# Fused normalised projections, attention, gated Fourier token mixing and output projection

A Trainium2 kernel in Tile, and a series of changes to it. Each change is traced through the code, then its result is given.

`phase_a` walks the token tiles through a slot plan: it normalises, projects and rotates them, stores q, k, v and the gates in DRAM tiles, and folds the tokens for the Fourier transform. One of its later slots already loads part of the keys into `K0`, which takes over the single slot of tag "k" from `room`. `phase_b` first computes score maxima with `grp`, `meta` and `red`, then streams score and value matmuls per head, while `f_step` works through `flist`: Fourier matmuls, `gather`, `trans` and `mix`. Each float32 operand of the mixing is split into two float16 halves and multiplied by `mm3`. Tile derives the semaphores and slot releases from the order in which the code touches each tile.

## The inputs

The reference program's inputs, by name, type and shape:

~~~text
x: float32 [1, 4096, 1024]
meta_tokens: float32 [16, 1024]
norm_g: float32 [1, 1024]
w_in: float32 [1, 1024, 2304]
w_fmix: float32 [1, 8, 64, 64]
b_fmix: float32 [1, 8, 64]
q_norm_g: float32 [1, 64]
k_norm_g: float32 [1, 64]
w_out: float32 [1, 1024, 1024]
final_g: float32 [1024]
~~~

## The kernel

This version passes the check below. Parts that the changes do not touch are left out, as marked.

~~~python
from contextlib import ExitStack
import numpy as np
import concourse.bass as bass
import concourse.tile as tile
from concourse import mybir
from concourse.masks import make_identity
F32 = mybir.dt.float32
F16 = mybir.dt.float16
BF16 = mybir.dt.bfloat16
I32 = mybir.dt.int32
AF = mybir.ActivationFunctionType
ALU = mybir.AluOpType
AX = mybir.AxisListType
PSUM = bass.MemoryType.PSUM
DRAM = bass.MemoryType.DRAM
P = 128
D = 1024
ND = 8
NTOK = 4096
NMETA = 16
L = NTOK + NMETA
NT = 32
HD = 64
NH = 8
NC_, NS_ = 264, 248
HALF = L // 2
QUART = L // 4
NM = 1024
NTAIL = QUART + 1 - NM
WS = 64.0
EPS = 1e-6
NW = 1792
QB = 512
NQB = NTOK // QB
FNORM = float(1.0 / np.sqrt(np.float64(L) * HD))
def emit(tc, a):
    nc = tc.nc
    V, S, T, G = nc.vector, nc.scalar, nc.tensor, nc.gpsimd
    dma = nc.sync.dma_start
    top = ExitStack()
    with top:
        top.enter_context(tc.manual_schedule())
        def pool(st, name, bufs=1, space=None):
            kw = {} if space is None else {"space": space}
            return st.enter_context(tc.tile_pool(name=name, bufs=bufs, **kw))
        dr = pool(top, "dr", 1, DRAM)
        q_d = dr.tile([NT, P, NH, P], F16, name="q_d")
        k_d = dr.tile([NT + 1, P, 4, P], F16, name="k_d")
        v_d = dr.tile([NT + 1, P, 2, 129], F16, name="v_d")
        fg_d = dr.tile([NTOK, 512], F32, name="fg_d")
        ag_d = dr.tile([NTOK, 512], F32, name="ag_d")
        mf_d = dr.tile([NTOK, 512], F32, name="mf_d")
        r_d = dr.tile([1, L + 1], F32, name="r_d")
        acs_d = dr.tile([2, P, 9, 2, 512], F16, name="acs_d")
        ge_d = dr.tile([4, P, 512], F32, name="ge_d")
        wo_d = dr.tile([2, P, ND, D], F16, name="wo_d")
        cst = pool(top, "cst")
        id32 = cst.tile([P, P], F32, name="id32")
        make_identity(nc, id32)
        id16 = cst.tile([P, P], F16, name="id16")
        V.tensor_copy(id16, id32)
        def mm3(out, lh, ll, rh, rl, first, last, skip=False):
            T.matmul(out, lh, rh, start=first, stop=False, skip_group_check=skip)
            T.matmul(out, lh, rl, start=False, stop=False, skip_group_check=skip)
            T.matmul(out, ll, rh, start=False, stop=last, skip_group_check=skip)
        sh1, sh2 = pool(top, "sh1"), pool(top, "sh2", 2)
        acs = {}
        def acs_load(ty):
            t = sh1.tile([P, 9, 2, 512], F16, tag="w", name="acs")
            dma(t[:, 0:8], acs_d[ty, :, 0:8])
            dma(t[:, 8, 0], acs_d[ty, :, 8, 0])
            acs[ty] = t
        cts = []
        def ct_load(u):
            ct = sh2.tile([P, 2, 18, P], F16, tag="c", name="ct")
            if u < 5:
                dma(ct, a["ce"][u])
            else:
                dma(ct[:, :, 0:17], a["cdo"][u - 5])
            cts.append(ct)
        kk = []
        def k_load(runs):
            if not kk:
                kk.append(sh1.tile([P, NT + 1, 2, P], F16, tag="k", name="K0"))
                nc.gpsimd.memset(kk[0][:, NT, :, NMETA:], 0.0)
            for t0, t1 in runs:
                n = P if t1 <= NT else NMETA
                dma(kk[0][:, t0:t1, :, :n], k_d[t0:t1, :, 0:2, :n].rearrange("t p a c->p t a c"))
# ... lines 89 to 93 left out
def phase_a(tc, a, pool, mm3, id16, id32, sc):
    nc = tc.nc
    V, S, T, G = nc.vector, nc.scalar, nc.tensor, nc.gpsimd
# ... lines 97 to 107 left out
    with ExitStack() as st:
# ... lines 109 to 115 left out
        wh = wp.tile([P, ND, NW], F16, name="wh")
        wl = wp.tile([P, ND, NW], F16, name="wl")
        wcs = ld["sh1"].tile([P, 2, ND, 512], F16, tag="w", name="wcs")
        wc = [wcs[:, i, :, 0:NC_] for i in range(2)]
        wsn = [wcs[:, i, :, NC_:] for i in range(2)]
        g64 = wp.tile([P, ND], F32, name="g64")
        gt = wp.tile([P, 2, 2, HD], F32, name="gt")
        rall = wp.tile([P, NT + 1], F32, name="rall")
        rw = wp.tile([P, NT + 1], F32, name="rw")
        dch = wp.tile([P, P], F32, name="dch")
        ksb = [wp.tile([P, 2, 2, 2, HD], F16, name=f"ks{i}") for i in range(2)]
        vsb = [wp.tile([P, 2, 129], F16, name=f"vst{i}") for i in range(3)]
        def rsqrt(y, x, tag):
            t = sm.tile(list(x.shape), F32, tag=tag, name=tag)
# ... lines 130 to 137 left out
        room = ld["sh1"].tile([P, 4, D], F32, tag="k", name="room")
        turn = [0]
        def big():
            turn[0] = (turn[0] + 1) % 4
            return room[:, turn[0]]
        late = []
        def store(dst, src):
            if late[:1] == [None]:
                dma(dst, src)
            else:
                late.append((dst, src))
        sums = {}
        def stat(t, ss, c):
            n = P if t < NT else NMETA
            xn = sums.pop(t)
            S.activation(xn[:n], xn[:n], AF.Square, accum_out=ss[:n, c:c + 1])
        def stat_load(t):
            n = P if t < NT else NMETA
            xn = big()
            dma(xn[:n], a["x"][t * P:(t + 1) * P] if t < NT else a["meta"])
            sums[t] = xn
        def stat_end(ts, ss):
            c0, c1 = pos[ts[0]], pos[ts[-1]] + 1
            V.tensor_scalar(out=ss, in0=ss, scalar1=1.0 / D, scalar2=EPS, op0=ALU.mult, op1=ALU.add)
            rsqrt(rall[:, c0:c1], ss, f"rt{c1 - c0}")
            V.tensor_scalar(out=rw[:, c0:c1], in0=rall[:, c0:c1], scalar1=1.0 / WS, scalar2=None, op0=ALU.mult)
        def stat_store(ts):
            c0, m = pos[ts[0]], len(ts)
            ps = pt.tile([P, 512], F32, tag="pt", name="pr")
            T.transpose(ps[:m, :P], rall[:, c0:c0 + m], id32)
            row = w1.tile([8, P], F32, tag="row", name="row")
# ... lines 169 to 176 left out
        def weff_load(c):
            wts[c] = big()
            dma(wts[c], a["wft"][c])
        def weff(c, hf):
            wt = wts[c]
            ps = pf.tile([P, 512], F32, tag="pf", name="pw")
# ... lines 183 to 185 left out
            tmp = w2.tile([P, 4, P], F32, tag="sq", name="wtmp")
# ... lines 187 to 199 left out
        def wload(c0, c1, i):
            w, k = c1 - c0, D // (c1 - c0)
            wt = big().rearrange("p (e c)->p e c", c=w)
            for e in range(0, k, 2):
                r0 = (i * k + e) * P
                dma(wt[:, e:e + 2], a["wr"][r0:r0 + 2 * P, c0:c1].rearrange("(e p) c->p e c", p=P))
            wts[c0, i] = wt
        def wsplit(c0, c1, i):
            k = D // (c1 - c0)
            wt = wts.pop((c0, i))
            for e in range(k):
                d = i * k + e
                S.activation(wh[:, d, c0:c1], wt[:, e], AF.Copy, scale=g64[:, d:d + 1])
                V.scalar_tensor_tensor(out=wl[:, d, c0:c1], in0=wt[:, e], scalar=g64[:, d:d + 1],
                                       in1=wh[:, d, c0:c1], op0=ALU.mult, op1=ALU.subtract)
        xs = {}
        def xload(t):
            n = P if t < NT else NMETA
            xt = w2.tile([P, ND, P], F32, tag="xt", name="xt")
            dma(xt[:, :, :n], a["xt"][t] if t < NT else a["mt"])
            cs = w2.tile([P, 2, HD], F32, tag="cs", name="cs")
            dma(cs[:n], a["rope"][t, :n])
            xs[t] = [n, xt, cs]
        def xsplit(t):
            n, xt, cs = xs[t]
            xh = w2.tile([P, ND, P], F16, tag="xh", name="xh")
            xl = w2.tile([P, ND, P], F16, tag="xl", name="xl")
            S.activation(xh[:, :, :n], xt[:, :, :n], AF.Copy)
            G.tensor_tensor(out=xl[:, :, :n], in0=xt[:, :, :n], in1=xh[:, :, :n], op=ALU.subtract)
            tab = w2.tile([P, 2, 2, HD], F32, tag="tab", name="tab")
            G.tensor_tensor(out=tab[:n], in0=gt[:n], in1=cs[:n].unsqueeze(1).broadcast_to([n, 2, 2, HD]),
                            op=ALU.mult)
            xs[t] = [n, xh, xl, tab]
        def proj(t, c0, c1):
            n, xh, xl, _ = xs[t]
            ps = pp.tile([P, 512], F32, tag="pp", name="ps")
# ... lines 236 to 254 left out
        def tile_kv(t):
            n = xs[t][0]
            rt = rw[:n, pos[t]:pos[t] + 1]
            if t < NT:
                z = live[t] = {k: w2.tile([P, 10, HD], F32, tag=k, name=k) for k in ("sq", "t1", "t2")}
            else:
                z = live[t] = {k: wp.tile([P, 2, HD], F32, name=k + "m") for k in ("sq", "t1", "t2")}
# ... lines 262 to 265 left out
            vs = w2.tile([P, 2, HD], F32, tag="vs", name="vs")
# ... lines 267 to 272 left out
        def tile_q(t):
            n = xs[t][0]
            qp = proj(t, 256, 768).rearrange("p (h c)->p h c", c=HD)
            S.activation(live[t]["sq"][:n, 0:8], qp, AF.Square, scale=rw[:n, pos[t]:pos[t] + 1])
            rot(t, qp, 0, 8, 0)
        def tile_norm(t):
            n, z = xs[t][0], live[t]
            h0 = 0 if t < NT else 8
            ssq = sm.tile([P, 10], F32, tag="ssq", name="ssq")
            rq = sm.tile([P, 10], F32, tag="rq", name="rq")
# ... lines 283 to 292 left out
        def tile_gate(t, c0, dst):
            ps = proj(t, c0, c0 + 512)
            go = w2.tile([P, 512], F32, tag=f"g{c0}", name=f"g{c0}")
            S.activation(go, ps, AF.Silu, scale=rw[:, pos[t]:pos[t] + 1])
            adma(dst[t * P:(t + 1) * P], go)
        def tile_stack(t):
            n, qn, ks = xs[t][0], live[t]["t1"], ksb[pos[t] % 2]
            kn = qn[:n, 8 - live[t]["o"]:]
            if t < NT:
                qs = live[t]["qs"] = w2.tile([P, NH, 2, HD], F16, tag="qs", name="qs")
# ... lines 303 to 307 left out
        def tile_tr(t):
            n, ks = xs.pop(t)[0], ksb[pos[t] % 2]
            z = live.pop(t)
            kt = pt.tile([P, 8, P], F16, tag="pt", name="kt")
            for i in range(4):
                T.transpose(kt[:, i, :n], ks[:n, i // 2, i % 2].rearrange("p a b->p (a b)"), id16[:n, :n])
            ko = w2.tile([P, 4, P], F16, tag="ko", name="ko")
            V.tensor_copy(ko[:, :, :n], kt[:, 0:4, :n])
            store(k_d[t, :, :, :n], ko[:, :, :n])
            if t < NT:
                qt = pt.tile([P, 8, P], F16, tag="pt", name="qt")
                for h in range(NH):
                    T.transpose(qt[:, (h % 2) * 4 + h // 2], z["qs"][:, h].rearrange("p a b->p (a b)"), id16)
                qo = w2.tile([P, NH, P], F16, tag="qo", name="qo")
# ... lines 322 to 324 left out
        def first(i):
            return i * P + (0 if i < 4 else 5) if i < 8 else 4 * P
        def fold_load(i, k):
            n = P if i < 8 else NTAIL
            if k == 0:
                fst["rb", i] = w1.tile([P, 4, P], F32, tag="rb", name="rb")
# ... lines 331 to 335 left out
            sg = ld["sh2"].tile([P, 2, ND, P], F32, tag="c", name="sg")
            dma(sg[:, :, :, :n], a["fx"][i, k] if i < 8 else a["ft"][k])
            fst["sg", i, k] = sg
        def fold_scale(i, k, e):
            n = P if i < 8 else NTAIL
            sg = fst["sg", i, k]
            rr = fst["rb", i][:, 2 * k + e, :n]
            if e == (0 if 4 <= i < 8 else 1):
                rr = rr[:, ::-1]
            G.tensor_tensor(out=sg[:, e, :, :n], in0=sg[:, e, :, :n],
                            in1=rr.unsqueeze(1).broadcast_to([P, ND, n]), op=ALU.mult)
        def fold_add(i, k):
            n = P if i < 8 else NTAIL
            sg = fst["sg", i, k]
            p = w1.tile([P, ND, P], F32, tag="pq", name="pq")
            V.tensor_tensor(out=p[:, :, :n], in0=sg[:, 0, :, :n], in1=sg[:, 1, :, :n], op=ALU.add)
            V.tensor_tensor(out=sg[:, 0, :, :n], in0=sg[:, 0, :, :n], in1=sg[:, 1, :, :n], op=ALU.subtract)
            fst["pd", i, k] = (p, sg[:, 0])
        def fold_hi(i, k, x):
            h = w2.tile([P, ND, P], F16, tag=f"fh{x}", name=f"fh{x}")
            fst["h", i, k, x] = h
            S.activation(h, fst["pd", i, k][x], AF.Copy)
        def fold_lo(i, k, x):
            l = w2.tile([P, ND, P], F16, tag=f"fl{x}", name=f"fl{x}")
            fst["l", i, k, x] = l
            (V if x else G).tensor_tensor(out=l, in0=fst["pd", i, k][x], in1=fst["h", i, k, x], op=ALU.subtract)
        def even_load(i):
            fst["ge", i] = w1.tile([P, 512], F32, tag="ge", name="ge")
            dma(fst["ge", i], ge_d[7 - i])
        def fproj(i, k, x):
# ... lines 366 to 368 left out
            ps = pf.tile([P, 512], F32, tag="pf", name="pf")
# ... lines 370 to 373 left out
            if i == 8:
                for odd in range(2):
                    o = ps[32 * odd:32 * odd + NTAIL, :nn]
                    tl = w1.tile([P, NC_], F16, tag="tl", name="tl")[:, :nn]
                    th = w1.tile([P, NC_], F16, tag="th", name="th")[:, :nn]
                    lt = w1.tile([P, NC_], F16, tag="lt", name="lt")[:, :nn]
# ... lines 380 to 387 left out
            elif k == 0:
                f = w1.tile([P, NC_], F32, tag=f"f0{x}", name=f"f0{x}")[:, :nn]
                S.activation(f, o, AF.Copy, scale=1.0 / WS)
                fst["f", i, x] = f
            else:
                f = fst.pop(("f", i, x))
                def put(g, ty, j):
                    hl = w2.tile([P, 2, NC_], F16, tag="ahl", name="ahl")[:, :, :nn]
                    S.activation(hl[:, 0], g, AF.Copy)
                    G.tensor_tensor(out=hl[:, 1], in0=g, in1=hl[:, 0], op=ALU.subtract)
                    dma(acs_d[ty, :, j, :, cs], hl)
                g = w1.tile([P, NC_], F32, tag="fe1", name="fe1")[:, :nn]
                V.scalar_tensor_tensor(out=g, in0=o, scalar=-1.0 / WS, in1=f, op0=ALU.mult, op1=ALU.add)
                put(g, 1, i)
                g = w1.tile([P, NC_], F32, tag="fe0", name="fe0")[:, :nn]
                V.scalar_tensor_tensor(out=g, in0=o, scalar=1.0 / WS, in1=f, op0=ALU.mult, op1=ALU.add)
                if i < 4:
                    dma(ge_d[i, :, cs], g)
                else:
                    ge = fst["ge", i][:, cs]
                    h = w1.tile([P, NC_], F32, tag="fe1", name="fe1")[:, :nn]
                    V.tensor_tensor(out=h, in0=ge, in1=g, op=ALU.add)
                    put(h, 0, 7 - i + 4 * x)
                    V.tensor_tensor(out=g, in0=ge, in1=g, op=ALU.subtract)
                    put(g, 0, 7 - i + 4 * (1 - x))
        def tail():
            pd = []
            for k in range(2):
                fold_scale(8, k, 0)
                fold_scale(8, k, 1)
                fold_add(8, k)
                p, d = fst["pd", 8, k]
                c = w1.tile([P, 2, ND, 8], F32, tag=f"tc{k}", name=f"tc{k}")
                V.tensor_copy(c[:, 0, :, :NTAIL], p[:, :, :NTAIL])
                V.tensor_copy(c[:, 1, :, :NTAIL], d[:, :, :NTAIL])
                pd.append(c)
            for x in range(2):
                f = w1.tile([P, ND, P], F32, tag="pq", name="pq")
                V.memset(f, 0.0)
                for c0, op in ((64, ALU.add), (32, ALU.subtract)):
                    V.tensor_tensor(out=f[:, :, c0:c0 + NTAIL], in0=pd[0][:, x, :, :NTAIL],
                                    in1=pd[1][:, x, :, :NTAIL], op=op)
                mir = f[:, :, 67:69][:, :, ::-1]
                V.tensor_tensor(out=f[:, :, 0:2], in0=f[:, :, 64:66], in1=mir, op=ALU.add)
                V.tensor_copy(f[:, :, 2:3], f[:, :, 66:67])
                V.tensor_tensor(out=f[:, :, 3:5], in0=f[:, :, 64:66], in1=mir, op=ALU.subtract)
                fst["pd", 8, 0] = (f, f)
                fold_hi(8, 0, x)
                fold_lo(8, 0, x)
        fix = {}
        def fix_load():
            fix["wst"] = w1.tile([P, ND, P], F32, tag="pq", name="wst").rearrange("p (e g) c -> p e g c", e=2)
            fix["sgn"] = wp.tile([P, 2], F32, name="sgn")
            dma(fix["wst"], a["wst"])
            dma(fix["sgn"], a["sgn"])
        def fix_prep():
            wst, sgn = fix["wst"], fix["sgn"]
            wv = w2.tile([P, ND, P], F32, tag="xt", name="wv").rearrange("p (e g) c -> p e g c", e=2)
            wvh, wvl = (ld["sh1"].tile([P, 2, 4, P], F16, tag=t, name=n) for t, n in (("mh", "wvh"), ("ml", "wvl")))
# ... lines 447 to 453 left out
        def wo_load(d):
            dma(room[:, d % 2], a["wo"][d * P:(d + 1) * P])
        def wo_split(d):
            wt, hl = room[:, d % 2], room[:, 2 + d % 2].bitcast(F16).rearrange("p (w c) -> p w c", w=2)
            S.activation(hl[:, 0], wt, AF.Copy, scale=WS)
            V.scalar_tensor_tensor(out=hl[:, 1], in0=wt, scalar=WS, in1=hl[:, 0], op0=ALU.mult, op1=ALU.subtract)
            for w in range(2):
                dma(wo_d[w, :, d], hl[:, w])
        PER, SLOTS = 12, 4
        plan = {}
        def at(slot, f, *args):
            plan.setdefault(slot, []).append((f, args))
        for c, hf in [(c, hf) for c in range(4) for hf in range(2)]:
            at(c * 2 + hf, weff, c, hf)
        for i in range(8):
            b = i * PER + 2
            if i < 7:
                ts = groups[i + 1]
                ss = sm.tile([P, len(ts)], F32, tag=f"ss{len(ts)}", name="ss", bufs=1)
                for c, t in enumerate(ts):
                    d = 2 * c if i == 0 else c
                    at(b + d, stat_load, t)
                    at(b + d + 2, stat, t, ss, c)
                at(b + (8 if i == 0 else len(ts) + 1), stat_end, ts, ss)
                at(b + (10 if i == 0 else len(ts) + 3), stat_store, ts)
            at(b + 11, fold_load, i + 1, 0)
            at(b + (17 if i < 7 else 12), fold_load, i + 1, 1)
            if i > 3:
                at(b + 8, even_load, i)
            for k in range(2):
                o = b + 6 * k
                at(o, fold_scale, i, k, 0)
                at(o + 1, fold_scale, i, k, 1)
                at(o + 2, fold_add, i, k)
                at(o + 3, fold_hi, i, k, 0)
                at(o + 4, fold_lo, i, k, 0)
                at(o + 4, fold_hi, i, k, 1)
                at(o + 5, fold_lo, i, k, 1)
                at(o + 9, fproj, i, k, 0)
                at(o + 12, fproj, i, k, 1)
        for d in range(10):
            if d > 1:
                at(7 * PER + 2 + d, wo_split, d - 2)
            if d < 8:
                at(7 * PER + 2 + d, wo_load, d)
        b = 8 * PER + 3
        at(b, tail)
        at(b + 3, fproj, 8, 0, 0)
        at(b + 4, fproj, 8, 0, 1)
        at(b + 5, ld["ct_load"], 0)
        at(b + 5, ld["ct_load"], 1)
        at(b + 8, ld["acs_load"], 0)
        at(b + 9, fix_load)
        at(b + 14, fix_prep)
        done = 27
        def runs(ts):
            out = [(t, t + 1) for t in ts if t == NT]
            for t in sorted(ts):
                if t < NT:
                    if out and out[-1][1] == t:
                        out[-1] = (out[-1][0], t + 1)
                    else:
                        out.append((t, t + 1))
            return out
        at(done * 4 + 2 - 3 * 4, ld["k_load"], runs(order[:done]))
        ld["rest"] = runs(order[done:])
        def deal(slot):
            for f, args in plan.pop(slot, ()):
                f(*args)
        dma(g64, a["g"])
        V.tensor_scalar(out=g64, in0=g64, scalar1=WS, scalar2=None, op0=ALU.mult)
        for t in vsb:
            G.memset(t, 1.0)
# ... lines 527 to 529 left out
        ss0 = wp.tile([P, 6], F32, name="ss0")
        G.memset(ss0, float(D))
        KV, QC, GA, GB = (0, 256), (256, 768), (768, 1280), (1280, 1792)
        warm = sm.tile([P, 6], F32, tag="warm", name="warm")
        S.activation(warm, ss0, AF.Copy)
        xload(NT)
        wload(*KV, 0)
# ... lines 537 to 633 left out
def phase_b(tc, a, pool, mm3, id32, id16, sc):
    nc = tc.nc
    V, S, T, G = nc.vector, nc.scalar, nc.tensor, nc.gpsimd
# ... lines 637 to 639 left out
    LAG = 5
    with ExitStack() as st:
# ... lines 642 to 650 left out
        K = [ld["kk"][0], bp.tile([P, NT + 1, 2, P], F16, name="K1")]
        VV = bp.tile([P, NT + 1, 2, 129], F16, name="VV")
        qA = [bp.tile([P, 4, NH, P], F16, name=f"qA{i}") for i in range(2)]
        qB = [bp.tile([P, 4, NH, P], F16, name=f"qB{i}") for i in range(2)]
        qP = [bp.tile([P, 4, 4, P], F16, name=f"qP{i}") for i in range(2)]
        nm = [bp.tile([P, P], F16, name=f"nm{i}") for i in range(2)]
# ... lines 657 to 663 left out
        def qload(b, part=(0, 1)):
            src = q_d[4 * b:4 * b + 4].rearrange("t p h c->p t h c")
            if 0 in part:
                for e in range(2):
                    dma(qP[b % 2][64 * e:64 * e + 64], src[0:64, :, 4 * e:4 * e + 4])
            if 1 in part:
                dma(qA[b % 2], src)
                dma(qB[b % 2][0:64], src[0:64])
        def k1_load():
            dma(K[1][:, NT, :, :NMETA], k_d[NT, :, 2:4, :NMETA])
            for i in range(2):
                s = slice(16 * i, 16 * i + 16)
                dma(K[1][:, s], k_d[s, :, 2:4].rearrange("t p a c->p t a c"))
        def v_load(i):
            if i == 3:
                dma(VV[:NMETA, NT], v_d[NT, :NMETA])
            s = slice(8 * i, 8 * i + 8)
            dma(VV[:, s], v_d[s].rearrange("t p a c->p t a c"))
        gts = {}
        def gload(i):
            b, p = pairs[i]
            g = w2.tile([P, 4, P], F32, tag="ag", name="ag")
            dma(g, ag_d[b * QB:(b + 1) * QB, p * P:(p + 1) * P].rearrange("(s p) c->p s c", p=P))
            gts[i] = g
        wvh, wvl = ld["wv"]
        bias, stk8 = (w2.tile([P, 512], F32, tag="mf", name=n) for n in ("bias", "stk8"))
        stk = w1.tile([P, 4, P], F32, tag="hh", name="stk")
        thl = w1.tile([P, 2, 2, 4, P], F16, tag="yo", name="thl")
        mos = w2.tile([P, 4, 512], F32, tag="ob", name="mo")
        fgs = {}
        stk8 = stk8.rearrange("p (g c)->p g c", c=P)
        def fix_load():
            dma(bias, a["bias"])
            V.memset(stk8[0:64], 0.0)
        EVEN = [(4 * P * v + (4, 2)[ty], 4, ty) for v in range(4) for ty in range(2)]
        ODD = [(2 * P * v + 1, 2, 2) for v in range(8)]
        LAST = (None, None, None)
        seq = EVEN + [LAST] + ODD + [LAST]
        unit = [0, 0, 1, 1, 2, 2, 3, 3] + list(range(4, 14))
        def dft_units(i, spare):
# ... lines 704 to 713 left out
            def one(x, slot, chunk, w, first, last):
                if not ps:
                    ps.append((pv if spare else pp).tile([P, 512], F32, tag="o" if spare else "po", name="pd"))
                cs = slice(0, NC_) if x == 0 else slice(NC_, 512)
                r = ps[0][:, cs]
                if chunk == 8:
                    T.matmul(r, ct[0:96, x, slot], src[0:96, 8, 0, cs], start=False, stop=last,
                             skip_group_check=True)
                else:
                    T.matmul(r, ct[:, x, slot + (w == 2)], src[:, chunk, int(w == 1), cs],
                             start=first, stop=False, skip_group_check=True)
            for x in range(2):
                row = []
                for s0, c0, n, st in parts:
                    row += [(x, s0 + 2 * c, c0 + c, w) for c in range(n) for w in range(3)] + [(x, st, 8, 0)]
                mms += [z + (k == 0, k == len(row) - 1) for k, z in enumerate(row)]
            def gather():
                rows = slice(32 * odd, 32 * odd + 4) if u is LAST else slice(0, P)
                sk = stk8 if u is LAST else stk
                c = ps[0][:4 if u is LAST else P]
                S.activation(sk[rows, :, 0:64], c[:, 0:256].rearrange("p (g c)->p g c", g=4), AF.Copy, scale=FNORM)
                hi = sk[rows, :, 64:].rearrange("p g (e c)->p g e c", e=2)
                S.activation(hi[:, :, :, 0], c[:, 256:264].rearrange("p (g e)->p g e", e=2), AF.Copy, scale=FNORM)
                S.activation(hi[:, :, :, 1:], c[:, NC_:].rearrange("p (g e c)->p g e c", g=4, e=2), AF.Copy,
                             scale=FNORM)
            return [(lambda z=z: one(*z)) for z in mms], gather
        behind, held = [], []
        def release():
            while held:
                dma(*held.pop(0))
        def catch_up():
            while behind:
                behind.pop(0)()
        def trans(u, early):
            n, sk = (64, stk8) if seq[u] is LAST else (P, stk)
            if early:
                ps = pq.tile([P, 512], F32, tag="s", name="s").rearrange("p (g c)->p g c", c=P)
            else:
                ps = pm.tile([P, 2, 512], F32, tag="m", name="m")[:, 0].rearrange("p (g c)->p g c", c=P)
            for g in range(4):
                T.transpose(ps[:, g, :n], sk[:n, g], id32[:n, :n])
            th, tl, thr, tlr = (thl[:, i, k, :, :n] for i in range(2) for k in range(2))
            S.activation(th, ps[:, :, :n], AF.Copy)
            S.activation(thr, th[:, :, ::-1], AF.Copy)
            def rest():
                V.tensor_tensor(out=tl, in0=ps[:, :, :n], in1=th, op=ALU.subtract)
                G.tensor_copy(tlr, tl[:, :, ::-1])
            if early:
                behind.append(rest)
            else:
                rest()
        def runs_of(i, ver):
            if seq[i] is not LAST:
                k0, st, _ = seq[i]
                if ver == 0:
                    skip = max(0, (NMETA - k0 + st - 1) // st)
                    return [(skip, P - skip, k0 + st * skip - NMETA, st)]
                return [(0, P, L - k0 - st * (P - 1) - NMETA, st)]
            if ver == 0:
                return [(0, 4, 2 * 1025 - NMETA, 2), (32, 4, 2 * 1024 + 1 - NMETA, 2)]
            return [(61, 3, L - 2 * 1027 - NMETA, 2), (28, 4, L - 2055 - NMETA, 2)]
        def rows(d, t0, n, st):
            return d[t0:t0 + st * (n - 1) + 1:st]
        def fg_load(u):
            fgu = fgs[u] = w2.tile([P, 2, 512], F32, tag="fgb", name="fgu")
            if seq[u] is LAST:
                V.memset(fgu[0:64], 0.0)
            elif seq[u][0] < NMETA:
                V.memset(fgu[0:32, 0], 0.0)
            for ver in range(2):
                for p0, n, t0, st in runs_of(u, ver):
                    dma(fgu[p0:p0 + n, ver], rows(fg_d, t0, n, st))
        def mix(u, early):
            n = 64 if seq[u] is LAST else P
            mo = mos[:, 2 * (u % 2):2 * (u % 2) + 2]
            if early:
                t = [pq.tile([P, 512], F32, tag="s", name="s") for _ in range(2)]
            else:
                t = pm.tile([P, 2, 512], F32, tag="m", name="m")
                t = [t[:, i] for i in range(2)]
            for ver in range(2):
                for g in range(4):
                    mm3(t[ver][:n, g * P:(g + 1) * P], thl[:, ver, 0, g, :n], thl[:, ver, 1, g, :n],
                        wvh[:, ver, g], wvl[:, ver, g], True, True)
            for ver in range(2):
                if early:
                    S.activation(mo[:n, ver], t[ver][:n], AF.Copy, scale=1.0 / WS)
                else:
                    V.scalar_tensor_tensor(out=mo[:n, ver], in0=t[ver][:n], scalar=1.0 / WS, in1=bias[:n],
                                           op0=ALU.mult, op1=ALU.add)
            if early:
                G.tensor_tensor(out=mo[:n], in0=mo[:n], in1=bias[:n].unsqueeze(1).broadcast_to([n, 2, 512]),
                                op=ALU.add)
            G.tensor_tensor(out=mo[:n], in0=mo[:n], in1=fgs.pop(u)[:n], op=ALU.mult)
            for ver in range(2):
                for p0, m, t0, st in runs_of(u, ver):
                    held.append((rows(mf_d, t0, m, st), mo[p0:p0 + m, ver]))
        flist = []
        SPARE = 8
        fcur = {}
        def f_fill():
            done = []
            for i, u in enumerate(seq):
                flist.append(("begin", i))
                flist.extend([("d", None)] * (50 if i > 8 else 52 if u is LAST else 26))
                flist.append(("gather", i))
                if i != 8:
                    done.append((len(flist), i))
                flist.extend([("gap", None)] * (12 if i == 8 else int(8 < i < 17)))
            for pos_, i in reversed(done):
                end = len(flist)
                flist.insert(min(pos_ + (21 if i < 8 else 34), end), ("t", (mix, i)))
                flist.insert(min(pos_ + (8 if i < 8 else 13), end), ("t", (trans, i)))
        f_fill()
        def f_step(n, heavy, early=False):
            while flist:
                k, arg = flist[0]
                if k == "begin":
                    mms, gather = dft_units(arg, arg % 2 == 0 and arg < SPARE)
                    fcur.update(mms=mms, gather=gather, i=arg)
                    if arg != 8:
                        fg_load(arg)
                elif k == "d":
                    if n == 0:
                        return
                    n -= 1
                    fcur["mms"].pop(0)()
                elif k == "gap":
                    flist.pop(0)
                    return
                elif k == "gather":
                    fcur["gather"]()
                    if arg + 1 < len(seq) and unit[arg] != unit[arg + 1] and unit[arg] + 2 < 14:
                        ld["ct_load"](unit[arg] + 2)
                    release()
                    if arg == 8:
                        ld["acs_load"](1)
                    flist.pop(0)
                    if not early:
                        return
                    continue
                else:
                    if not heavy:
                        return
                    heavy -= 1
                    f, u = arg
                    f(u, early)
                flist.pop(0)
        woh, wol = [], []
        def wo_load():
            woh.append(ld["sh1"].tile([P, ND, D], F16, tag="w", name="woh"))
            wol.extend(ld["sh2"].tile([P, 4, D], F16, tag="c", name="wol") for _ in range(2))
            for d in range(0, ND, 2):
                dma(woh[0][:, d:d + 2], wo_d[0, :, d:d + 2])
                dma(wol[d // 4][:, d % 4:d % 4 + 2], wo_d[1, :, d:d + 2])
        met, rowt = {}, []
        def max_units(i):
            b, p = pairs[i]
            kv, q, n = p // 2, qP[b % 2], nm[i % 2]
            mx = sm.tile([P, 4, 2, 8], F32, tag="mx", name="mx")
            def grp(s, c):
                t = pm.tile([P, 2, 512], F32, tag="m", name="m")
                for e in range(2):
                    rs = slice(64 * e, 64 * e + 64)
                    T.matmul(t[:, e], q[rs, s, p], K[kv][rs, 4 * c:4 * c + 4, 0], start=True, stop=True)
                V.tensor_reduce(mx[:, s, :, c], t, axis=AX.X, op=ALU.max)
            def meta():
                ps = range(4) if b else range(p, p + 2)
                if p == 0:
                    met[b] = sm.tile([P, 2, 4, 4], F32, tag="met", name="met")
                t = pm.tile([P, 2, 512], F32, tag="m", name="m")
                for x in ps:
                    for e in range(2):
                        rs = slice(64 * e, 64 * e + 64)
                        for s in range(4):
                            o = 64 * x + 16 * s
                            T.matmul(t[:, e, o:o + 16], q[rs, s, x], K[x // 2][rs, NT, 0, :NMETA],
                                     start=x == ps[0] and s == 0, stop=True, skip_group_check=x > ps[0] or s > 0)
                mb = met[b][:, :, ps[0]:ps[-1] + 1]
                V.tensor_reduce(mb, t[:, :, 64 * ps[0]:64 * ps[-1] + 64].rearrange("p e (x s k)->p e x s k", s=4, k=16),
                                axis=AX.X, op=ALU.max)
                V.tensor_scalar(out=mb, in0=mb, scalar1=-1.0 / 256.0, scalar2=None, op0=ALU.mult)
            def red():
                m = sm.tile([P, 4, 2], F32, tag="mm", name="mm")
                V.tensor_reduce(m, mx, axis=AX.X, op=ALU.max)
                V.scalar_tensor_tensor(out=n[:, 64:72].rearrange("p (e s)->p e s", s=4),
                                       in0=m.rearrange("p s e->p e s"), scalar=-1.0 / 256.0,
                                       in1=met[b][:, :, p], op0=ALU.mult, op1=ALU.min)
            def fin():
                t = pm.tile([P, 2, 512], F32, tag="m", name="m")
                T.matmul(t[:, 0, :P], n, id16, start=True, stop=True)
                rowt.append(t)
            def put():
                t = rowt.pop()
                V.tensor_tensor(
                    out=qB[b % 2].rearrange("p s (e q) c->p e s q c", e=2)[64:72, :, :, p],
                    in0=t[64:72, 0, :P].unsqueeze(1).unsqueeze(1).broadcast_to([8, 2, 4, P]),
                    in1=id32[64:72, 64:72].rearrange("p (e s)->p e s", s=4).unsqueeze(3).broadcast_to([8, 2, 4, P]),
                    op=ALU.mult)
            order = [(s, c) for c in (0, 3, 4, 7, 1, 2, 5, 6) for s in range(4)]
            first = p == 0 or (b == 0 and p == 2)
            return [(lambda s=s, c=c: grp(s, c)) for s, c in order], [meta] if first else [], red, fin, put
        obs = {}
        def stream(i):
            b, p = pairs[i]
            kv = p // 2
            if p == 0:
                obs[b] = w2.tile([P, 4, 512], F32, tag="ob", name="ob")
            ob = obs[b]
            out = []
            for e in range(2):
# ... lines 925 to 927 left out
                for t in range(NT + 1):
                    out.append(step(h, kv, t, qa, qb, acc, ob, gts[i][:, :, e * HD:(e + 1) * HD]))
            return out
        def step(h, kv, t, qa, qb, acc, ob, gate):
            d = {}
            def qk(eng):
                s = pq.tile([P, 512], F32, tag="s", name="s")
                T.matmul(s, K[kv][:, t, 0], qa, start=True, stop=False)
                T.matmul(s, K[kv][:, t, 1], qb, start=False, stop=True)
                pe = wk.tile([P, 512], F32, tag="pe", name="pe")
                rr = wk.tile([P, 512], F16, tag="rr", name="rr")
# ... lines 939 to 942 left out
            def pvm():
                if t == 0:
                    acc.append(pv.tile([P, 512], F32, tag="o", name="o"))
# ... lines 946 to 960 left out
                if t == NT:
                    tt = w2.tile([P, 452], F32, tag="tt", name="tt")
                    rc = sm.tile([P, 4], F32, tag="rc", name="rc")
# ... lines 964 to 973 left out
        def load_mf(b, s):
            mf = w2.tile([P, 512], F32, tag="mf", name="mf")
            dma(mf, mf_d[b * QB + s * P:b * QB + s * P + P])
            pst[b, s] = [mf, None]
        def load_xr(b, s):
            xr = pst[b, s][-1] = w2.tile([P, D], F32, tag="xr", name="xr")
            dma(xr, a["x"][b * QB + s * P:b * QB + s * P + P])
        def out_load(b, s):
            load_mf(b, s)
            load_xr(b, s)
        def out_tr(b, s):
            mf, xr = pst[b, s]
            t = pm.tile([P, 2, 512], F32, tag="m", name="m")
# ... lines 987 to 990 left out
            mh = ld["sh1"].tile([P, 8, P], F16, tag="mh", name="mh")
            ml = ld["sh1"].tile([P, 8, P], F16, tag="ml", name="ml")
# ... lines 993 to 995 left out
        def out_units(b, s):
            d = {}
            def one(k, j):
                mh, ml, xr = pst[b, s]
                if j == 0:
                    d["po"] = pp.tile([P, 512], F32, tag="po", name="po")
                cs = slice(k * 512, (k + 1) * 512)
                i, w = j // 3, j % 3
                T.matmul(d["po"], (ml if w == 2 else mh)[:, i],
                         wol[i // 4][:, i % 4, cs] if w == 1 else woh[0][:, i, cs], start=j == 0, stop=j == 23)
                if j == 23:
                    if k == 0:
                        d["hh"] = w1.tile([P, D], F32, tag="hh", name="hh")
                    V.scalar_tensor_tensor(out=d["hh"][:, cs], in0=d["po"], scalar=1.0 / WS, in1=xr[:, cs],
                                           op0=ALU.mult, op1=ALU.add)
            return [[(lambda k=k, j=j: one(k, j)) for j in range(24)] for k in range(2)], d
        def out_end(b, s, d):
            xr, hh = pst.pop((b, s))[-1], d["hh"]
            ss = sm.tile([P, 1], F32, tag="ss", name="ss")
            rf = sm.tile([P, 1], F32, tag="rf", name="rf")
            def square():
                S.activation(xr, hh, AF.Square, accum_out=ss)
            t = sm.tile([P, 1], F32, tag="r1t", name="r1t")
            h = sm.tile([P, 1], F32, tag="r1h", name="r1h")
            def guess():
                V.tensor_scalar(out=ss, in0=ss, scalar1=1.0 / D, scalar2=EPS, op0=ALU.mult, op1=ALU.add)
                root0(rf, ss, t, h)
            def newton():
                root1(rf, t, h)
            def scale():
                yo = w1.tile([P, D], F32, tag="yo", name="yo")
                V.scalar_tensor_tensor(out=yo, in0=hh, scalar=rf, in1=fgb[0], op0=ALU.mult, op1=ALU.mult)
                t0 = b * QB + s * P
                dma(a["out"][t0:t0 + P], yo)
            return square, guess, newton, newton, newton, scale
        def root0(y, x, t, h):
            V.tensor_scalar(out=t.bitcast(I32), in0=x.bitcast(I32), scalar1=1, scalar2=None,
                            op0=ALU.logical_shift_right)
            V.tensor_scalar(out=y.bitcast(I32), in0=t.bitcast(I32), scalar1=-1, scalar2=0x5F3759DF,
                            op0=ALU.mult, op1=ALU.add)
            V.tensor_scalar(out=h, in0=x, scalar1=-0.5, scalar2=None, op0=ALU.mult)
        def root1(y, t, h):
            V.tensor_scalar(out=t, in0=y, scalar1=y, scalar2=h, op0=ALU.mult, op1=ALU.mult)
            V.tensor_scalar(out=y, in0=t, scalar1=1.5, scalar2=y, op0=ALU.add, op1=ALU.mult)
        AT = [0, 5, 9, 15, 19, 23, 26, 30, 34, 38, 42, 45, 49, 52, 55, 58]
        MT, TR, O0, O1 = 60, 12, 15, 39
        NORM = [9, 13, 17, 21, 28, 32]
        fgb = []
        qload(0, (0,))
        f_step(50, 0)
        gs, meta, red, fin, put = max_units(0)
        gs += meta
        n = 0
        INIT = 11
        while gs:
            gs.pop(0)()
            catch_up()
            if gs:
                gs.pop(0)()
            f_step(INIT, 1, True)
            n += 1
            if n == 1:
                fix_load()
                ld["k_load"](ld["rest"])
            elif n == 4:
                qload(0, (1,))
            elif n == 13:
                v_load(0)
                gload(0)
        catch_up()
        red()
        f_step(22, 1, True)
        catch_up()
        fin()
        f_step(12, 0, True)
        put()
        assert fcur["i"] >= SPARE
        def block0(g, mid):
            if g < 3:
                v_load(g + 1)
            if g == 8:
                k1_load()
            catch_up()
            if 6 <= g < 4 * 66:
                f_step(3 if g % 2 else 2, 1 if mid else 0)
            if not flist and not fgb:
                assert g < 4 * 66 - 6
                fgb.append(w2.tile([P, D], F32, tag="fgb", name="fgb"))
# ... lines 1084 to 1086 left out
        pend = []
        prev = None
        for i, (b, p) in enumerate(pairs):
            if p == 1 and b + 1 < NQB:
                qload(b + 1)
            if i > 4:
                out_load(b - 1, p)
            elif i == 4:
                load_mf(0, 0)
            gs, last = [], {}
            if i + 1 < len(pairs):
                gs, meta, red, fin, put = max_units(i + 1)
                last = {61: red, 63: fin, 64: put}
# ... lines 1100 to 1141 left out
        def tail_tr(s, part):
            src = pst[b, s][0] if part == 0 else obs[b][:, s]
            t = pq.tile([P, 512], F32, tag="s", name="s")
# ... lines 1145 to 1151 left out
        def tail_mm(s, part):
            if part == 0:
                accs[s] = pm.tile([P, 2, 512], F32, tag="m", name="m")
# ... lines 1155 to 1161 left out
        def tail_end(s):
            acc, xr = accs.pop(s), pst.pop((b, s))[1]
            yo = w1.tile([P, D], F32, tag="yo" if s % 2 else "hh", name="yo")
            ss = sm.tile([P, 2], F32, tag="ss2", name="ss2")
            rf = sm.tile([P, 1], F32, tag="rf", name="rf")
# ... lines 1167 to 1175 left out
            t = sm.tile([P, 1], F32, tag="r1t", name="r1t")
            h = sm.tile([P, 1], F32, tag="r1h", name="r1h")
# ... lines 1178 to 1214 left out
def fold_order():
    p = np.arange(P)
    return np.concatenate([i * P + p if i < 4 else (i + 1) * P + 4 - p for i in range(8)]
                          + [4 * P + np.arange(NTAIL)])
def shape_constants():
    f16 = np.float16
    def split(m):
        h = m.astype(f16)
        return h, (m - h.astype(np.float64)).astype(f16)
# ... lines 1224 to 1324 left out
def kernel(**inputs):
# ... lines 1326 to 1329 left out
    aps = {k: nc.dram_tensor(k, v.shape, mybir.dt.from_np(v.dtype), kind="ExternalInput").ap()
           for k, v in arrays.items()}
    aps["out"] = nc.dram_tensor("out", (NTOK, D), F32, kind="ExternalOutput").ap()
# ... lines 1333 to 1337 left out
~~~

## The check

Each version is built for the chip and then run in the instruction-level simulator with its race detector on. The run must end, and the outputs must be finite and agree with the reference within bounds. A version can fail by a data race (a PSUM bank conflict among them), a semaphore race, a deadlock, NaN or inf, wrong values, a read of memory that it has not written, or a refusal by the build. The simulator fills memory that was never written with NaN and refuses most reads of bytes that still belong to an earlier tile. Tile gives a tile its slot at its first write; tiles of one tag take their slots in the order in which the code first writes them, while other ready work may be reordered; a deadlock over slots is found when the kernel is built.

## Change 1, to the kernel above

~~~diff
--- before.py
+++ after.py
@@ -1056,16 +1056,13 @@
             n += 1
             if n == 1:
                 fix_load()
-                ld["k_load"](ld["rest"])
-            elif n == 4:
+            elif n == 2:
                 qload(0, (1,))
-            elif n == 13:
+            elif n == 7:
                 v_load(0)
                 gload(0)
-        catch_up()
         red()
         f_step(22, 1, True)
-        catch_up()
         fin()
         f_step(12, 0, True)
         put()
@@ -1075,9 +1072,8 @@
                 v_load(g + 1)
             if g == 8:
                 k1_load()
-            catch_up()
             if 6 <= g < 4 * 66:
-                f_step(3 if g % 2 else 2, 1 if mid else 0)
+                f_step(3 if g % 3 else 2, 1 if mid else 0)
             if not flist and not fgb:
                 assert g < 4 * 66 - 6
                 fgb.append(w2.tile([P, D], F32, tag="fgb", name="fgb"))
~~~

The change drops the `ld["k_load"](ld["rest"])` call and three of the four printed `catch_up()` calls, moves `qload`, `v_load(0)` and `gload(0)` to earlier iterations, and alters the `f_step` count in `block0`. Two things are to be checked: whether every tile of `K0` that `grp` and `qk` read has been loaded, and whether `tl` and `tlr` in `thl` are written before `mix` reads them.

`K0` has tag "k" in `sh1`, a pool of one buffer, where `room` had the slot before it. Its keys come only through `k_load`. Plan slot 27 * 4 + 2 - 12 = 98 loads `runs(order[:done])` with `done = 27`. The other 6 of the 33 token tiles are in `ld["rest"]`, and the removed line was the printed call that loaded them. `grp` reads `K[kv][rs, 4 * c:4 * c + 4, 0]` for c = 0 to 7, all 32 full tiles, and `meta` reads tile `NT`. At least five of the six are full tiles, so they are read while their bytes still belong to `room`, and the simulator refuses this. A chip would score against stale data.

With `early` set, `trans` still runs `behind.append(rest)`, and only `catch_up` empties `behind`. The call inside the loop remains and serves units 0 to 6. `trans` of unit 7 runs in `f_step(22, 1, True)` after the loop, and no printed call follows it, so its `tl` and `tlr` are not written: a second fault. `mix` of unit 7 would read the halves that unit 6 left in `thl` and give bad numbers, which are judged at the outputs; the refused read of `K0` ends the run before any comparison.

Verdict: it reads memory that it has not written, or goes out of bounds.

Result: the version read memory that it had not written, or went out of bounds.

~~~text
RuntimeError: Attempt to read data for sbuf tensor K0_6658 (id: 719) accessed memory that's potentially conflicting with
  - room_119 (line 138, 
~~~

## Change 2, to the kernel above

~~~diff
--- before.py
+++ after.py
@@ -755,13 +755,8 @@
             th, tl, thr, tlr = (thl[:, i, k, :, :n] for i in range(2) for k in range(2))
             S.activation(th, ps[:, :, :n], AF.Copy)
             S.activation(thr, th[:, :, ::-1], AF.Copy)
-            def rest():
-                V.tensor_tensor(out=tl, in0=ps[:, :, :n], in1=th, op=ALU.subtract)
-                G.tensor_copy(tlr, tl[:, :, ::-1])
-            if early:
-                behind.append(rest)
-            else:
-                rest()
+            V.tensor_tensor(out=tl, in0=ps[:, :, :n], in1=th, op=ALU.subtract)
+            G.tensor_copy(tlr, tl[:, :, ::-1])
         def runs_of(i, ver):
             if seq[i] is not LAST:
                 k0, st, _ = seq[i]
~~~

The change makes `trans` issue the `tl` subtraction and the `tlr` copy at once in every case, instead of queuing them in `behind` when `early` is set. Two things are to be checked: whether `ps` of tag `"s"` still belongs to `trans` when the subtraction reads it, and whether `tl` and `tlr` are complete before the `mm3` calls in `mix` read them.

In the early path `ps` is a tile of tag "s". Four transposes write it; the copy to `th` and the subtraction into `tl` read it. Both readers now stand in `trans` itself, ahead of the next tile of that tag; Tile's release of `ps` waits for both, so a later first write into its slot cannot overtake the subtraction. The subtraction reads only `ps` and `th`, produced by earlier lines from `sk`, which `gather` filled before. Nothing it waits for needs a later "s" tile, so no circle closes. It has one PSUM input, which the Trainium skill's PSUM page permits for VectorE.

`f_fill` inserts `(trans, i)` 8 entries after unit i's gather and `(mix, i)` 21 entries after it for i < 8, 13 and 34 for i from 9 to 16, and for the last unit both at the end of the list with `trans` ahead, so `trans` comes first. The writes of `tl` and `tlr` precede the reads in `mm3` in code, and Tile places waits on VectorE and GpSimd for them. The next `trans` overwrites `thl` only after this `mix` in the list, which is tracked too. `behind` stays empty, so each `catch_up()` does nothing.

Verdict: it passes the check.

Result: the version passed the check.

## Change 3, to the kernel above

~~~diff
--- before.py
+++ after.py
@@ -796,14 +796,8 @@
                     mm3(t[ver][:n, g * P:(g + 1) * P], thl[:, ver, 0, g, :n], thl[:, ver, 1, g, :n],
                         wvh[:, ver, g], wvl[:, ver, g], True, True)
             for ver in range(2):
-                if early:
-                    S.activation(mo[:n, ver], t[ver][:n], AF.Copy, scale=1.0 / WS)
-                else:
-                    V.scalar_tensor_tensor(out=mo[:n, ver], in0=t[ver][:n], scalar=1.0 / WS, in1=bias[:n],
-                                           op0=ALU.mult, op1=ALU.add)
-            if early:
-                G.tensor_tensor(out=mo[:n], in0=mo[:n], in1=bias[:n].unsqueeze(1).broadcast_to([n, 2, 512]),
-                                op=ALU.add)
+                V.scalar_tensor_tensor(out=mo[:n, ver], in0=t[ver][:n], scalar=1.0 / WS, in1=bias[:n],
+                                       op0=ALU.mult, op1=ALU.add)
             G.tensor_tensor(out=mo[:n], in0=mo[:n], in1=fgs.pop(u)[:n], op=ALU.mult)
             for ver in range(2):
                 for p0, m, t0, st in runs_of(u, ver):
~~~

The change makes `mix` scale and add `bias` in one vector instruction per `ver` in every case, removing the separate scalar and GpSimd instructions of the `early` path. Two things are to be checked: whether `fix_load` has issued the load of `bias` before the first early `mix` reads it, and whether the early `t` tiles of tag `"s"` are released without a circular wait.

`f_step(50, 0)` takes `begin` 0, 26 matmuls and `gather` 0, then returns because `early` is false. The first loop pass calls `f_step(11, 1, True)`: `begin` 1, 7 matmuls, `trans` of unit 0, 4 matmuls. Then n is 1 and `fix_load()` issues `dma(bias, a["bias"])`. `mix` of unit 0 stands behind 20 matmuls of unit 1, so the second pass reaches it after 9 more. The write of `bias` precedes its first read, and Tile makes the vector instruction wait for that DMA.

The two early `t` tiles are filled by 2 * 4 * 3 = 24 matmuls and then read by one vector instruction each, their only reader. That instruction waits for those matmuls, for `bias`, and for the store of the same half of `mos` from unit u - 2, which `release()` issued at `gather` u - 1. The matmuls wait for `thl`, finished by `catch_up()` between the passes, since `heavy` is 1 and admits one of `trans` and `mix` per call. No wait points at a later "s" tile. Scaling by 1/64 is exact, so the sum keeps its value.

Verdict: it passes the check.

Result: the version passed the check.

## Change 4, on top of change 2

This one passes the check and is taken as given; later changes start from it.

~~~diff
--- before.py
+++ after.py
@@ -417,7 +417,7 @@
                 fold_scale(8, k, 1)
                 fold_add(8, k)
                 p, d = fst["pd", 8, k]
-                c = w1.tile([P, 2, ND, 8], F32, tag=f"tc{k}", name=f"tc{k}")
+                c = w1.tile([P, 2, ND, 8], F32, tag=("tl", "th")[k], name=f"tc{k}")
                 V.tensor_copy(c[:, 0, :, :NTAIL], p[:, :, :NTAIL])
                 V.tensor_copy(c[:, 1, :, :NTAIL], d[:, :, :NTAIL])
                 pd.append(c)
@@ -475,7 +475,7 @@
                     at(b + d, stat_load, t)
                     at(b + d + 2, stat, t, ss, c)
                 at(b + (8 if i == 0 else len(ts) + 1), stat_end, ts, ss)
-                at(b + (10 if i == 0 else len(ts) + 3), stat_store, ts)
+                at(b + (10 if i == 0 else 9 if len(ts) > 4 else len(ts) + 3), stat_store, ts)
             at(b + 11, fold_load, i + 1, 0)
             at(b + (17 if i < 7 else 12), fold_load, i + 1, 1)
             if i > 3:
@@ -516,7 +516,24 @@
                         out.append((t, t + 1))
             return out
         at(done * 4 + 2 - 3 * 4, ld["k_load"], runs(order[:done]))
-        ld["rest"] = runs(order[done:])
+        at((NT - 3) * 4 + 2, ld["k_load"], runs(order[done:-2]))
+        ld["rest"] = runs(order[-2:])
+        mx0 = ld["mx0"] = ld["sh1"].tile([P, 4, 2, 8], F32, tag="mx0", name="mx0")
+        def q0_load():
+            fst["q0"] = w1.tile([P, 4, P], F16, tag="rb", name="q0")
+            for e in range(2):
+                dma(fst["q0"][64 * e:64 * e + 64], q_d[0:4].rearrange("t p h c->p t h c")[0:64, :, 4 * e])
+        def max0(s, c):
+            for e in range(2):
+                rs = slice(64 * e, 64 * e + 64)
+                ps = pf.tile([P, 512], F32, tag="pf", name="pm")
+                fst["pm", e] = ps
+                T.matmul(ps, fst["q0"][rs, s], ld["kk"][0][rs, 4 * c:4 * c + 4, 0], start=True, stop=True)
+            for e in range(2):
+                V.tensor_reduce(mx0[:, s, e, c:c + 1], fst["pm", e], axis=AX.X, op=ALU.max)
+        at(b + 6, q0_load)
+        for k, (c, s_) in enumerate((c, s_) for c in (0, 3, 4, 7) for s_ in range(4)):
+            at(b + 7 + min(k, 13), max0, s_, c)
         def deal(slot):
             for f, args in plan.pop(slot, ()):
                 f(*args)
@@ -737,13 +754,10 @@
                 S.activation(hi[:, :, :, 1:], c[:, NC_:].rearrange("p (g e c)->p g e c", g=4, e=2), AF.Copy,
                              scale=FNORM)
             return [(lambda z=z: one(*z)) for z in mms], gather
-        behind, held = [], []
+        held = []
         def release():
             while held:
                 dma(*held.pop(0))
-        def catch_up():
-            while behind:
-                behind.pop(0)()
         def trans(u, early):
             n, sk = (64, stk8) if seq[u] is LAST else (P, stk)
             if early:
@@ -814,7 +828,7 @@
                 flist.append(("gather", i))
                 if i != 8:
                     done.append((len(flist), i))
-                flist.extend([("gap", None)] * (12 if i == 8 else int(8 < i < 17)))
+                flist.extend([("gap", None)] * (16 if i == 8 else int(8 < i < 17)))
             for pos_, i in reversed(done):
                 end = len(flist)
                 flist.insert(min(pos_ + (21 if i < 8 else 34), end), ("t", (mix, i)))
@@ -865,7 +879,7 @@
         def max_units(i):
             b, p = pairs[i]
             kv, q, n = p // 2, qP[b % 2], nm[i % 2]
-            mx = sm.tile([P, 4, 2, 8], F32, tag="mx", name="mx")
+            mx = ld["sh1"].tile([P, 4, 2, 8], F32, tag="mx0", name="mx") if i else ld["mx0"]
             def grp(s, c):
                 t = pm.tile([P, 2, 512], F32, tag="m", name="m")
                 for e in range(2):
@@ -887,7 +901,7 @@
                 mb = met[b][:, :, ps[0]:ps[-1] + 1]
                 V.tensor_reduce(mb, t[:, :, 64 * ps[0]:64 * ps[-1] + 64].rearrange("p e (x s k)->p e x s k", s=4, k=16),
                                 axis=AX.X, op=ALU.max)
-                V.tensor_scalar(out=mb, in0=mb, scalar1=-1.0 / 256.0, scalar2=None, op0=ALU.mult)
+                S.activation(mb, mb, AF.Copy, scale=-1.0 / 256.0)
             def red():
                 m = sm.tile([P, 4, 2], F32, tag="mm", name="mm")
                 V.tensor_reduce(m, mx, axis=AX.X, op=ALU.max)
@@ -905,7 +919,7 @@
                     in0=t[64:72, 0, :P].unsqueeze(1).unsqueeze(1).broadcast_to([8, 2, 4, P]),
                     in1=id32[64:72, 64:72].rearrange("p (e s)->p e s", s=4).unsqueeze(3).broadcast_to([8, 2, 4, P]),
                     op=ALU.mult)
-            order = [(s, c) for c in (0, 3, 4, 7, 1, 2, 5, 6) for s in range(4)]
+            order = [(s, c) for c in ((0, 3, 4, 7, 1, 2, 5, 6) if i else (2, 6, 1, 5)) for s in range(4)]
             first = p == 0 or (b == 0 and p == 2)
             return [(lambda s=s, c=c: grp(s, c)) for s, c in order], [meta] if first else [], red, fin, put
         obs = {}
@@ -1037,30 +1051,26 @@
         NORM = [9, 13, 17, 21, 28, 32]
         fgb = []
         qload(0, (0,))
+        ld["k_load"](ld["rest"])
+        fix_load()
         f_step(50, 0)
         gs, meta, red, fin, put = max_units(0)
         gs += meta
         n = 0
-        INIT = 11
+        INIT = 20
         while gs:
-            gs.pop(0)()
-            catch_up()
-            if gs:
-                gs.pop(0)()
-            f_step(INIT, 1, True)
+            for f in gs[:2]:
+                f()
+            gs = gs[2:]
+            f_step(INIT, 2, True)
             n += 1
             if n == 1:
-                fix_load()
-                ld["k_load"](ld["rest"])
-            elif n == 4:
                 qload(0, (1,))
-            elif n == 13:
+            elif n == 7:
                 v_load(0)
                 gload(0)
-        catch_up()
         red()
         f_step(22, 1, True)
-        catch_up()
         fin()
         f_step(12, 0, True)
         put()
@@ -1070,9 +1080,8 @@
                 v_load(g + 1)
             if g == 8:
                 k1_load()
-            catch_up()
             if 6 <= g < 4 * 66:
-                f_step(3 if g % 2 else 2, 1 if mid else 0)
+                f_step(3 if g % 3 else 2, 1 if mid else 0)
             if not flist and not fgb:
                 assert g < 4 * 66 - 6
                 fgb.append(w2.tile([P, D], F32, tag="fgb", name="fgb"))
~~~

## Change 5, on top of change 4

~~~diff
--- before.py
+++ after.py
@@ -805,14 +805,8 @@
                     mm3(t[ver][:n, g * P:(g + 1) * P], thl[:, ver, 0, g, :n], thl[:, ver, 1, g, :n],
                         wvh[:, ver, g], wvl[:, ver, g], True, True)
             for ver in range(2):
-                if early:
-                    S.activation(mo[:n, ver], t[ver][:n], AF.Copy, scale=1.0 / WS)
-                else:
-                    V.scalar_tensor_tensor(out=mo[:n, ver], in0=t[ver][:n], scalar=1.0 / WS, in1=bias[:n],
-                                           op0=ALU.mult, op1=ALU.add)
-            if early:
-                G.tensor_tensor(out=mo[:n], in0=mo[:n], in1=bias[:n].unsqueeze(1).broadcast_to([n, 2, 512]),
-                                op=ALU.add)
+                V.scalar_tensor_tensor(out=mo[:n, ver], in0=t[ver][:n], scalar=1.0 / WS, in1=bias[:n],
+                                       op0=ALU.mult, op1=ALU.add)
             G.tensor_tensor(out=mo[:n], in0=mo[:n], in1=fgs.pop(u)[:n], op=ALU.mult)
             for ver in range(2):
                 for p0, m, t0, st in runs_of(u, ver):
@@ -1052,7 +1046,6 @@
         fgb = []
         qload(0, (0,))
         ld["k_load"](ld["rest"])
-        fix_load()
         f_step(50, 0)
         gs, meta, red, fin, put = max_units(0)
         gs += meta
@@ -1065,6 +1058,8 @@
             f_step(INIT, 2, True)
             n += 1
             if n == 1:
+                fix_load()
+            elif n == 2:
                 qload(0, (1,))
             elif n == 7:
                 v_load(0)
~~~

The change uses one vector instruction per `ver` in `mix` for scaling and `bias`, and moves `fix_load()` and `qload(0, (1,))` to the ends of the loop's first and second iterations. Two things are to be checked: whether `qA[0]` and `qB[0]` are loaded before `qk` reads them, and whether `fix_load` issues the load of `bias` before the first `mix` reads it.

`qload(0, (1,))` fills `qA[0]` and rows 0 to 63 of `qB[0]`; `put()` writes rows 64 to 71. The loop has 16 `grp` units plus `meta`, two per pass, so 9 passes, and n = 2 is reached. Of the query tiles, `grp` and `meta` read only `qP`, loaded by `qload(0, (0,))`. The `qk` steps belong to `stream`, run from the loop over `pairs` after `put()`, so both buffers are loaded before them.

`f_step(50, 0)` takes `begin` 0, 26 matmuls and `gather` 0, then returns. In the list after it, `trans` of unit 0 stands behind 7 matmuls of unit 1 and `mix` behind 20. The first pass calls `f_step(20, 2, True)`: `begin` 1, 7 matmuls, `trans` with `heavy` going 2 to 1, then 13 matmuls, which bring n to 0. The next entry is `mix`. Its branch tests only `heavy`, still 1, so `mix` of unit 0 runs and reads `bias[:n]`. Only after that call does n become 1 and `fix_load()` issue `dma(bias, a["bias"])`. The read precedes the only write of `bias` and meets bytes an earlier tile left; a chip would add stale values there.

Verdict: it reads memory that it has not written, or goes out of bounds.

Result: the version read memory that it had not written, or went out of bounds.

~~~text
RuntimeError: Attempt to read data for sbuf tensor bias_7967 (id: 856) accessed memory that's potentially conflicting with
  - wv_7566 (line 445, 
~~~
